# A change to a kernel

A Trainium2 kernel in raw Bass. Each change is traced through the code before it is run; then its result is given, and at the end why.

## The inputs

From the reference program:

~~~python
D_MODEL = 1024
BATCH = 1
SEQ = 1024
DEPTH = 1
DEC_BATCH = 8
DEC_SEQ = 4
PAST_LEN = 4096
PAGE_SIZE = 128
HEAD_DIM = 64
ATT_HEADS = 8
ATT_KV_HEADS = 2
ATT_REP = ATT_HEADS // ATT_KV_HEADS
CMP_BLOCK = 32
CMP_STRIDE = 16
CMP_HIDDEN = 64
SEL_BLOCK = 64
SEL_TOPN = 16
WINDOW = 512
SEL_Q_BLOCK = 64
WIN_Q_BLOCK = 128
N_BUCKETS = 32
MAX_DISTANCE = 128
SSD_HEADS = 8
SSD_HEAD_DIM = 64
SSD_GROUPS = 2
SSD_REP = SSD_HEADS // SSD_GROUPS
SSD_STATE = 64
SSD_CONV = 4
SSD_CHUNK = 128
D_ATT = ATT_HEADS * HEAD_DIM
D_SSD = SSD_HEADS * SSD_HEAD_DIM
D_MIX = D_ATT + D_SSD
D_KV = ATT_KV_HEADS * HEAD_DIM
D_CONV = D_SSD + 2 * SSD_GROUPS * SSD_STATE
D_FF = ((8 * D_MODEL // 3 + 255) // 256) * 256
OFF_KV = D_ATT
OFF_GATE = OFF_KV + 6 * D_KV
OFF_Z = OFF_GATE + 3 * ATT_HEADS
OFF_XBC = OFF_Z + D_SSD
OFF_DT = OFF_XBC + D_CONV
D_IN = OFF_DT + SSD_HEADS
RMS_EPS = 1e-6
SEL_FORCE = 1e30
kernel_name = 'hymba_nsa_ssd_step'
~~~

The reference program's inputs, by name, type and shape:

~~~text
x_prompt: float32 [1, 1024, 1024]
x_sample: float32 [8, 4, 1024]
cache_k_cmp: float32 [1, 320, 128, 2, 64]
cache_v_cmp: float32 [1, 320, 128, 2, 64]
cache_k_sel: float32 [1, 320, 128, 2, 64]
cache_v_sel: float32 [1, 320, 128, 2, 64]
cache_k_win: float32 [1, 8, 512, 2, 64]
cache_v_win: float32 [1, 8, 512, 2, 64]
state_conv: float32 [1, 8, 3, 768]
state_ssm: float32 [1, 8, 8, 64, 64]
page_table: int32 [8, 32]
norm_mix: float32 [1, 1024]
w_in: float32 [1, 1024, 2592]
q_norm: float32 [1, 64]
k_norm: float32 [1, 64]
cmp_pe: float32 [1, 2, 32, 64]
cmp_w1: float32 [1, 2, 32, 64, 64]
cmp_w2: float32 [1, 2, 64, 64]
rel_bias: float32 [32, 8]
conv_w: float32 [1, 4, 768]
conv_b: float32 [1, 768]
dt_bias: float32 [1, 8]
a_log: float32 [1, 8]
d_skip: float32 [1, 8]
ssd_norm: float32 [1, 512]
w_out: float32 [1, 1024, 1024]
norm_ffn: float32 [1, 1024]
w_gate: float32 [1, 1024, 2816]
w_up: float32 [1, 1024, 2816]
w_down: float32 [1, 2816, 1024]
~~~

## The kernel

This version passes the check below. Parts that the changes do not touch are left out, as marked.

~~~python
import math
from collections import deque, namedtuple
from contextlib import ExitStack, contextmanager
import numpy as np
import concourse.bass as bass
from concourse import mybir
from concourse.alu_op_type import AluOpType as ALU
ACT = mybir.ActivationFunctionType
AX = mybir.AxisListType
F32 = mybir.dt.float32
U32 = mybir.dt.uint32
I32 = mybir.dt.int32
P = 128
DM, SEQ, DB, DS, PAST, PAGE = 1024, 1024, 8, 4, 4096, 128
HD, NH, NG, REP = 64, 8, 2, 4
# ... lines 16 to 29 left out
KT = DM // P
TOK = SEQ + NS
# ... lines 32 to 35 left out
HI, LO = 0, 1
TERMS = ((HI, HI), (HI, LO), (LO, HI))
# ... lines 38 to 60 left out
    at, out = 0, []
# ... lines 62 to 123 left out
W_RING, X_RING, EV_RING, RAW_RING = 3, 3, 3, 3
PIECE = TOK // 3
# ... lines 126 to 139 left out
def stage_project(nc, io, m):
# ... lines 141 to 164 left out
    TA, TB, SUMS, SIDE = m.bank[4], m.bank[5], m.bank[6], m.bank[7]
# ... lines 166 to 170 left out
    wp = a("w_in_parts", [P, W_RING, 2, KT, P], F32R)
    sq = a("squares", [P, 2, PIECE])
    rs = a("head_rstd", [P, 2, PIECE])
    early = Region(nc, m.att_end, m.end)
# ... lines 175 to 196 left out
    N_CMP = SEQ // CSTRIDE
# ... lines 198 to 228 left out
    FIRST_WIN = (SEQ - WIN) // P
# ... lines 230 to 233 left out
    with stage(nc, "x_loaded*3 raw_landed*3 first_landed*3 w_first w_hi w_ready x_root x_scaled x_turned u_whole u_hi u_ready projected taken_a "
# ... lines 235 to 269 left out
        with nc.Block() as block:
# ... lines 271 to 389 left out
            def _(pe):
# ... lines 391 to 423 left out
                def turn_back(b, i):
# ... lines 425 to 431 left out
                    lo, hi = back_groups[i]
# ... lines 433 to 443 left out
                def compress(kv):
# ... lines 445 to 452 left out
                    for t in range(CSTRIDE):
                        for g in range(NG):
                            rows_ = slice(64 * g, 64 * g + 64)
                            mm = nc.tensor.matmul((SUMS, SIDE)[g][:, kv * P:kv * P + N_CMP + 2],
# ... lines 457 to 459 left out
                def project_hidden(kv):
                    pe.wait_ge(s.w2_loaded, 32)
                    pe.wait_ge(s.hidden_done, kv + 1)
                    for g in range(NG):
                        at = (2 + kv) * P + g * HD
                        mm = nc.tensor.matmul(SUMS[0:N_CMP, at:at + HD], hid[:, kv, g, :], w2[:, kv, :], start=True, stop=True)
# ... lines 466 to 482 left out
                for i, (b, p) in enumerate(items):
                    if i >= 4:
                        taken(pe, i - 4)
                    for k in range(KT):
# ... lines 487 to 490 left out
                        mm = product(i, k)
# ... lines 492 to 530 left out
            def _(act):
# ... lines 532 to 538 left out
                def u_hi(j):
                    for h in range(2):
                        act.wait_ge(s.u_whole, 2 * j + h + 1)
                        nc.scalar.activation(u[:, HI, 4 * h:4 * h + 4, j * P:j * P + rows[j]],
                                             ut_of(j)[:, 4 * h:4 * h + 4, 0:rows[j]], ACT.Copy).then_inc(s.u_hi, 1)
# ... lines 544 to 604 left out
                def copy_back(b, i):
                    k = n_back[b, i]
                    lo, hi = back_groups[i]
# ... lines 608 to 719 left out
            def _(dve):
# ... lines 721 to 736 left out
                def u_lo(j):
                    r = slice(j * P, j * P + rows[j])
                    for h in range(2):
                        dve.wait_ge(s.u_hi, 2 * j + h + 1)
                        nc.vector.tensor_tensor(u[:, LO, 4 * h:4 * h + 4, r], ut_of(j)[:, 4 * h:4 * h + 4, 0:rows[j]],
                                                u[:, HI, 4 * h:4 * h + 4, r].bitcast(F32), ALU.subtract).then_inc(s.u_ready, 1)
# ... lines 743 to 933 left out
def stage_ssd(nc, io, m):
# ... lines 935 to 977 left out
    with stage(nc, "padded zeroed db_ready sums_ready sums_taken ex_ready s0_turned s0_taken cm_ready cpad_ready diag_ready bm_ready "
# ... lines 979 to 981 left out
        with nc.Block() as block:
# ... lines 983 to 1139 left out
            def _(pool):
# ... lines 1141 to 1155 left out
                def gate(i):
# ... lines 1157 to 1174 left out
            def _(dve):
# ... lines 1176 to 1266 left out
                def finish(i):
                    for g in range(NG):
                        part = out(i)[:, 256 * g:256 * (g + 1)]
# ... lines 1270 to 1299 left out
def stage_prompt_attention(nc, io, m):
# ... lines 1301 to 1306 left out
    SLOTS_P = 4
# ... lines 1308 to 1340 left out
    with stage(nc, "gates_out gates_in tables cmp_loaded q_second q_third q_loaded*4 scored prepared exp_done rated scaled turned copied_v copied_a weighted o_taken dve_c") as s:
        def copied(engine, F):
            engine.wait_ge(s.copied_a if by_act[F] else s.copied_v, copies_before[F])
        with nc.Block() as block:
# ... lines 1345 to 1392 left out
            def _(pe):
                def scores(u, i):
# ... lines 1395 to 1409 left out
                    for h, (a, b) in enumerate(halves(keys)):
                        rows = slice(64 * h, 64 * h + 64)
                        mm = nc.tensor.matmul(m.bank[2 * (n % 2) + h][:, 0:b - a], q[rows, :],
                                              m.kd[rows, branch, g, lo + a:lo + b], start=True, stop=True)
                    if branch == 1:
                        mm = nc.tensor.matmul(m.bank[2 * (n % 2)][:, 384:384 + cmp_keys(t)], q[0:64, :],
                                              m.kcd[0:64, g, 0:cmp_keys(t)], start=True, stop=True)
                    mm.then_inc(s.scored, 1)
                def turn(v, f):
                    t, g, rp = units[v]
                    F = first_fill[v] + f
                    if F >= 3:
                        copied(pe, F - 3)
                    for k, (br, _, col, width) in enumerate(fills(v)[f]):
                        pe.wait_ge(s.scaled, 2 * v + (1 if br == SEL else 2))
                        src = psel if br == SEL else pwc
                        for r in range(2):
                            x = nc.tensor.transpose(m.bank[4 + F % 3][0:width, (2 * k + r) * P:(2 * k + r + 1) * P],
                                                    src[:, v % RING_P, r, col:col + width], c("ident"))
                    x.then_inc(s.turned, 1)
                def weigh(v, f):
                    t, g, rp = units[v]
                    F = first_fill[v] + f
# ... lines 1433 to 1435 left out
                    for k, (br, kt, col, width) in enumerate(fills(v)[f]):
                        x = (m.vc[0:width, g * HD:(g + 1) * HD] if br == CMP else
                             m.v[:, kt, 0 if br == SEL else 1, g * HD:(g + 1) * HD])
                        for r in range(2):
                            mm = nc.tensor.matmul(m.bank[7][64 * r:64 * r + 64, 0:P], x, pt[0:width, F % SLOTS_P, k, r, :],
# ... lines 1441 to 1455 left out
            def copy(engine, v, f):
                F = first_fill[v] + f
                engine.wait_ge(s.turned, F + 1)
                if F >= SLOTS_P:
                    engine.wait_ge(s.weighted, F - SLOTS_P + 1)
                widths = [x[3] for x in fills(v)[f]]
                dst, src = pt[:, F % SLOTS_P, :, :, :], m.bank[4 + F % 3][:, :].rearrange("p (k r q) -> p k r q", k=2, r=2)
                whole = sum(1 for x in widths if x == P)
                parts = [(dst[:, 0:whole, :, :], src[:, 0:whole, :, :])] if whole else []
                if whole < len(widths):
                    parts.append((dst[0:widths[-1], whole, :, :], src[0:widths[-1], whole, :, :]))
                for to, have in parts:
                    x = nc.scalar.activation(to, have, ACT.Copy) if by_act[F] else nc.vector.tensor_copy(to, have)
                x.then_inc(s.copied_a if by_act[F] else s.copied_v, 1)
# ... lines 1470 to 1499 left out
            def _(pool):
                for u in range(U):
                    t, g, rp = units[u]
                    gate = lambda r, br: m.gates[:, t, 3 * head(u, r) + br:3 * head(u, r) + br + 1]
# ... lines 1504 to 1514 left out
            def _(dve):
# ... lines 1516 to 1566 left out
                for u in range(U + BEHIND):
                    for i in range(4):
                        if u < U:
                            prepare(u, i)
                        if u >= BEHIND:
                            for f in share(u - BEHIND, i):
                                F = first_fill[u - BEHIND] + f
# ... lines 1574 to 1587 left out
def sample_order():
# ... lines 1589 to 1592 left out
    weights = lambda hb: [("weights", hb, i) for i in range(10)]
# ... lines 1594 to 1629 left out
def sample_attention(nc, io, m, w):
    c = m.c
    order, chunks = sample_order(), sample_chunks()
    at = {fill: f for f, fill in enumerate(order)}
# ... lines 1634 to 1648 left out
    with stage(nc, "turned copied_v copied_a used grouped win_k_in win_v_in shifted added hidden_done projected "
# ... lines 1650 to 1652 left out
        def copied(engine, f):
# ... lines 1654 to 1661 left out
        with nc.Block() as block:
# ... lines 1663 to 1712 left out
            def _(pe):
                def turn(f):
                    if f >= n_fills:
                        return
                    if f >= 3:
                        copied(pe, f - 3)
                    kind, hb, i = order[f][:3]
                    if kind == "comp":
                        u, q = hb, i
                        G = 2 * u + q // 4
                        pe.wait_ge(s.grouped, 2 * G + 2)
                        pieces = [(w.xr[:, G % 2, h, g * 512 + (q % 4) * P:g * 512 + (q % 4 + 1) * P], P)
                                  for g in range(NG) for h in range(2)]
                    elif kind == "keys":
                        h, sg, b = i // 4, i % 4, order[f][3]
                        chunk = ("keys", hb, h, sg // 2, b)
                        chunk_here(pe, chunk)
                        pieces = [(ring(chunk)[:, ((4 * sg + k) % 8) * P:((4 * sg + k) % 8 + 1) * P], P) for k in range(4)]
                    elif kind == "kc":
                        pe.wait_ge(s.k_normed, hb + 1)
                        pieces = [(w.kraw[:, hb, (4 * i + j) * P:(4 * i + j + 1) * P], P) for j in range(4)]
                    elif kind == "win":
                        pe.wait_ge(s.win_k_in, 16 * (hb + 1))
                        pieces = [(w.wk[:, i, j * P:(j + 1) * P], P) for j in range(4)]
                    elif i < 8:
                        pe.wait_ge(s.s_exp, 4 * hb + i // 2 + 1)
                        pieces = [(w.ss[:, DS + (4 * i + k) * P:DS + (4 * i + k + 1) * P], P) for k in range(4)]
                    elif i == 8:
                        pe.wait_ge(s.c_weights, hb + 1)
                        pe.wait_ge(s.w_exp, hb + 1)
                        pieces = [(w.pc[:, 0:P], P), (w.pc[:, P:2 * P], P), (w.sw[:, 0:P], P), (w.sw[:, P:2 * P], P)]
                    else:
                        pieces = [(w.sw[:, 2 * P:3 * P], P), (w.sw[:, 3 * P:4 * P], P), (w.sw[:, WIN:WIN + DS], DS),
                                  (w.ss[:, 0:DS], DS)]
                    for k, (src, width) in enumerate(pieces):
                        x = nc.tensor.transpose(m.bank[3 + f % 3][0:width, k * P:(k + 1) * P], src, c("ident"))
                    x.then_inc(s.turned, 1)
                def compress(f, u, q):
# ... lines 1751 to 1758 left out
                    mm = nc.tensor.matmul(m.bank[u % 2][:, :], m.cmp.w1[:, u % 2, q, :, :].rearrange("p j h -> p (j h)"),
                                          w.fill[:, f % SLOTS, :], start=(q == 0), stop=(q == 7))
                    mm.then_inc(s.used, 1)
                def project(u):
# ... lines 1763 to 1765 left out
                    for h in range(2):
                        for g in range(NG):
                            mm = nc.tensor.matmul(m.bank[2][:, (2 * h + g) * HD:(2 * h + g + 1) * HD],
# ... lines 1769 to 1771 left out
                def score_compressed(f, hb):
# ... lines 1773 to 1776 left out
                    for b in range(B4):
                        mm = nc.tensor.matmul(m.bank[6][32 * b:32 * b + 32, 0:255], w.q[:, hb, b, :],
                                              w.kcT[:, b * 256:b * 256 + 255], start=True, stop=True)
                    mm.then_inc(s.used, 2)
                    for br, keys in enumerate((m.ksTs, m.kwTs)):
                        for b in range(B4):
                            t0 = (hb * B4 + b) * DS
                            mm = nc.tensor.matmul(m.bank[6][32 * b:32 * b + 32, 256 + DS * br:256 + DS * (br + 1)],
# ... lines 1785 to 1790 left out
                def score(f, hb, j):
# ... lines 1792 to 1799 left out
                    for b in range(B4):
                        mm = nc.tensor.matmul(m.bank[(j + 1) % 2][32 * b:32 * b + 32, :], w.q[:, hb, b, :],
                                              w.fill[:, (f - 3 + b) % SLOTS, :], start=True, stop=True)
                    mm.then_inc(s.used, 4)
                def score_window(f, hb):
# ... lines 1805 to 1807 left out
                    for b in range(B4):
                        mm = nc.tensor.matmul(m.bank[1][32 * b:32 * b + 32, :], w.q[:, hb, b, :],
                                              w.fill[:, (f - 3 + b) % SLOTS, :], start=True, stop=True)
                    mm.then_inc(s.used, 4)
# ... lines 1812 to 1819 left out
                def weigh(f, hb, i):
# ... lines 1821 to 1830 left out
                    for k in range(4):
# ... lines 1832 to 1834 left out
                        for b in range(B4):
                            mm = nc.tensor.matmul(m.bank[bank][32 * b:32 * b + 32, col:col + P],
                                                  pt[0:rows, k, 32 * b:32 * b + 32], value(hb, b, n),
                                                  start=n in (0, 32, 34), stop=n in (39, 33, 38))
                    mm.then_inc(s.used, 1)
# ... lines 1840 to 1858 left out
            def copy(engine, f):
                kind, hb, i = order[f][:3]
                engine.wait_ge(s.turned, f + 1)
                if f >= SLOTS:
                    engine.wait_ge(s.used, f - SLOTS + 1)
                bank = m.bank[3 + f % 3]
                dst = w.kcT[:, 512 * i:512 * (i + 1)] if kind == "kc" else w.fill[:, f % SLOTS, :]
                parts = [(dst, bank[:, :])]
                if kind == "weights" and i == 9:
                    parts = [(dst[:, 0:256], bank[:, 0:256]), (dst[0:DS, 256:512], bank[0:DS, 256:512])]
                for to, src in parts:
                    if ACT_FILLS[f]:
                        x = nc.scalar.activation(to, src, ACT.Copy)
                    else:
                        x = nc.vector.tensor_copy(to, src)
                x.then_inc(s.copied_a if ACT_FILLS[f] else s.copied_v, 1)
            def weights_turned(engine, i):
                engine.wait_ge(s.turned, at["weights", 0, i] + 1)
            @block.scalar
            def _(act):
                chain = Chain(act, s.act_c)
                def shift(u):
# ... lines 1881 to 1883 left out
                    nc.scalar.activation(w.up[:, :, :], m.bank[u % 2][CHID:P, :].rearrange("p (g n) -> p g n", g=NG),
                                         ACT.Copy).then_inc(s.shifted, 1)
# ... lines 1886 to 1900 left out
                def compressed_exp(hb):
# ... lines 1902 to 1904 left out
                    nc.scalar.activation(w.pc[:, 0:255], m.bank[6][:, 0:255], ACT.Exp, bias=w.nm[:, hb, 0:1],
                                         accum_out=w.sum[:, hb, 0:1]).then_inc(s.c_exp, 1)
                def raw_scores(hb, j):
# ... lines 1908 to 1910 left out
                    nc.scalar.activation(w.ss[:, DS + j * 512:DS + (j + 1) * 512], m.bank[(j + 1) % 2][:, :],
                                         ACT.Copy).then_inc(s.raw_taken, 1)
                def window_exp(hb):
                    act.wait_ge(s.w_ready, hb + 1)
                    nc.scalar.activation(w.sw[:, :], w.sw[:, :], ACT.Exp, bias=w.nm[:, hb, 1:2],
                                         accum_out=w.sum[:, hb, 1:2]).then_inc(s.w_exp, 1)
                def scores_exp(hb, e):
                    act.wait_ge(s.s_ready, hb + 1)
                    part = w.ss[:, (DS + 1024 * e if e else 0):DS + 1024 * (e + 1)]
                    nc.scalar.activation(part, part, ACT.Exp, bias=w.nm[:, hb, 2:3],
                                         accum_out=w.sum[:, hb, 2 + e:3 + e]).then_inc(s.s_exp, 1)
# ... lines 1922 to 1944 left out
            def _(dve):
# ... lines 1946 to 2054 left out
                def combine(hb):
                    used(dve, "weights", hb, 9)
                    o = w.os[:, hb, :]
                    chain(nc.vector.tensor_scalar(o, m.bank[6][:, 0:P], m.gate_rows[:, hb, 0:1], None, ALU.mult))
                    chain(nc.vector.scalar_tensor_tensor(o, m.bank[6][:, P:2 * P], w.rs[:, hb, 2:3], o, ALU.mult, ALU.add))
                    nc.vector.scalar_tensor_tensor(o, m.bank[7][:, 0:P], w.rs[:, hb, 1:2], o, ALU.mult,
                                                   ALU.add).then_inc(s.o_ready, 1)
# ... lines 2062 to 2135 left out
    w.sum = sb("row_sums_s", [P, 2, 7])
# ... lines 2137 to 2141 left out
def stage_finish_mixer(nc, io, m):
# ... lines 2143 to 2160 left out
    with stage(nc, "o_loaded x_loaded*3 w_loaded*8 w_hi w_split turned mT_hi mT_ready mixed h_ready h_stored h_normed "
                   "h_turned u_whole u_sum u_hi u_split h_root h_rstd act_c h_early") as s:
        with nc.Block() as block:
# ... lines 2164 to 2189 left out
            def _(act):
                chain = Chain(act, s.act_c)
                def mix_hi(j):
                    for h in range(2):
# ... lines 2194 to 2197 left out
                        nc.scalar.activation(mT[:, j % 2, HI, 4 * h:4 * h + 4, 0:rows[j]], mixed_T(j, h),
                                             ACT.Copy).then_inc(s.mT_hi, 1)
# ... lines 2200 to 2206 left out
                for k in range(KT):
                    act.wait_ge(s.w_loaded[k], 16)
                    nc.scalar.activation(wo[:, HI, k, :], raw[:, k, :], ACT.Copy).then_inc(s.w_hi, 1)
                for j in range(n + 1):
                    if j + 1 < n:
                        mix_hi(j + 1)
                    if j >= 1:
                        i = j - 1
                        statistics(i)
                        for p in {5: range(7)}.get(i, ()):
                            act.wait_ge(s.u_sum, 5)
                            x_hi = m.u[0, PRODUCTS[p], HI]
                            nc.scalar.activation(x_hi[:, :, :], m.u_whole[0, PRODUCTS[p]][:, :, :], ACT.Copy).then_inc(s.u_hi, 1)
            @block.tensor
            def _(pe):
                def turn(src, r, banks, sem, first=0):
                    for k in range(first, KT):
                        i = nc.tensor.transpose(m.bank[banks[k // 4]][:, (k % 4) * P:(k % 4) * P + r],
                                                src[:, k * P:(k + 1) * P], c("ident")[0:r, 0:r])
                        if k % 4 == 3:
                            i.then_inc(sem, 1)
# ... lines 2228 to 2233 left out
                def turn_h(j):
                    pe.wait_ge(s.h_normed, j + 1)
                    if j >= 1:
                        pe.wait_ge(s.u_whole, 2 * j)
                    turn(x[0:rows[j], j % 3, :], rows[j], (4, 5), s.h_turned)
                turn_mix(0)
                for j in range(n):
# ... lines 2241 to 2246 left out
                    for h in range(2):
                        for k in range(KT):
                            if j == 0 and h == 0:
                                pe.wait_ge(s.w_split, k + 1)
                            for a, b in TERMS:
                                mm = nc.tensor.matmul(m.bank[2 * (j % 2) + h][0:r, :], mT[:, j % 2, a, k, 0:r],
                                                      wo[:, b, k, h * 512:(h + 1) * 512],
                                                      start=(k == 0 and (a, b) == TERMS[0]),
                                                      stop=(k == KT - 1 and (a, b) == TERMS[-1]))
                        mm.then_inc(s.mixed, 1)
# ... lines 2257 to 2260 left out
            def _(dve):
                def mix_lo(j):
                    for h in range(2):
                        dve.wait_ge(s.mT_hi, 2 * j + h + 1)
                        nc.vector.tensor_tensor(mT[:, j % 2, LO, 4 * h:4 * h + 4, 0:rows[j]], mixed_T(j, h),
                                                mT[:, j % 2, HI, 4 * h:4 * h + 4, 0:rows[j]].bitcast(F32),
                                                ALU.subtract).then_inc(s.mT_ready, 1)
                mix_lo(0)
                for k in range(KT):
                    dve.wait_ge(s.w_hi, k + 1)
                    nc.vector.tensor_tensor(wo[:, LO, k, :], raw[:, k, :], wo[:, HI, k, :].bitcast(F32),
                                            ALU.subtract).then_inc(s.w_split, 1)
                for j in range(n + 1):
                    if j + 1 < n:
                        mix_lo(j + 1)
                    if j >= 1:
# ... lines 2277 to 2279 left out
                        for h in range(2):
                            dve.wait_ge(s.mixed, 2 * i + h + 1)
                            part = m.mix[0:r, i, h * 512:(h + 1) * 512]
                            nc.vector.tensor_tensor(part, m.bank[2 * (i % 2) + h][0:r, :],
# ... lines 2284 to 2289 left out
                        for h in range(2):
# ... lines 2291 to 2293 left out
                            for q in range(i * P // QUARTER, (i * P + r - 1) // QUARTER + 1):
                                t0, t1 = max(i * P, q * QUARTER), min(i * P + r, (q + 1) * QUARTER)
                                x_part = nc.vector.tensor_tensor(
                                    m.u_whole[q // 2, U_WHOLE[h, q % 2]][:, :, t0 - q * QUARTER:t1 - q * QUARTER],
                                    four(m.bank[4 + h], r)[:, :, t0 - i * P:t1 - i * P],
                                    m.gffn[:, 4 * h:4 * h + 4].unsqueeze(2).broadcast_to([P, 4, t1 - t0]), ALU.mult)
                            x_part.then_inc(s.u_whole, 1)
                        if i == 4:
                            dve.wait_ge(s.u_whole, 2 * i + 2)
                        for k in {4: range(5)}.get(i, ()):
                            p, a, b, op = U_SUMS[k]
                            if k >= 3:
                                dve.wait_ge(s.u_sum, k)
                            nc.vector.tensor_tensor(m.u_whole[0, p][:, :, :], m.u_whole[0, a][:, :, :], m.u_whole[0, b][:, :, :],
                                                    op).then_inc(s.u_sum, 1)
                        for p in {5: range(3), 6: range(3, 7)}.get(i, ()):
                            dve.wait_ge(s.u_hi, p + 1)
                            lo = m.u[0, PRODUCTS[p], LO]
                            nc.vector.tensor_tensor(lo[:, :, :], m.u_whole[0, PRODUCTS[p]][:, :, :], m.u[0, PRODUCTS[p], HI][:, :, :].bitcast(F32),
                                                    ALU.subtract).then_inc(s.u_split, 1)
FT = DFF // P
QUARTER = TOK // 4
PRODUCTS = (1, 3, 5, 4, 2, 6, 7)
U_WHOLE = {(0, 0): 2, (0, 1): 6, (1, 0): 7, (1, 1): 5}
U_SUMS = ((1, 2, 5, ALU.add), (3, 6, 5, ALU.subtract), (4, 7, 2, ALU.subtract), (6, 2, 6, ALU.add), (7, 7, 5, ALU.add))
W_SUMS = {1: ((0, 0), (1, 1), ALU.add), 5: ((0, 0), (0, 1), ALU.add), 2: ((1, 0), (1, 1), ALU.add),
          6: ((1, 0), (0, 0), ALU.subtract), 7: ((0, 1), (1, 1), ALU.subtract)}
SUM_AT = {i: k + 1 for k, (i, _, _, _) in enumerate(U_SUMS)}
# ... lines 2322 to 2325 left out
def place_token_sums(nc, m, u0, u1_low, u1, u1_last):
    kh = KT // 2
    size = kh * QUARTER * 4
    m.u, m.u_whole = {}, {}
    def put(tg, i, part, offset):
        m.u[tg, i, part] = nc.alloc_sbuf_tensor_at(f"u_sum_{tg}_{i}_{part}", [P, kh, QUARTER], F32R, offset=offset)
        if part == LO:
            m.u_whole[tg, i] = nc.alloc_sbuf_tensor_at(f"u_whole_{tg}_{i}", [P, kh, QUARTER], F32, offset=offset)
    for k, i in enumerate(range(1, 8)):
        for part in (HI, LO):
            put(0, i, part, u0 + (2 * k + part) * size)
    for k, i in enumerate((2, 5, 6)):
        put(1, i, LO, u1_low + k * size)
    rest = [(i, part) for i in range(1, 8) for part in (HI, LO) if not (part == LO and i in (2, 5, 6, 7))]
    for k, (i, part) in enumerate(rest):
        put(1, i, part, u1 + k * size)
    put(1, 7, LO, u1_last)
def opening(t):
    return t[0] is None and t[1] == 0
def stage_ffn_up(nc, io, m):
# ... lines 2346 to 2352 left out
             io.w_up.rearrange("o (c p) (f q) -> p (o c) f q", p=P, q=2 * P)]
    kh = KT // 2
    mid = Region(nc, m.u1_end, m.mix_start)
    top = Region(nc, m.gate_raw_end, m.end)
    up_raw = top("w_up_raw", [P, KT, 2 * P])
    raw = [m.gate_raw, up_raw]
    wp, w_whole = {}, {}
    for n in range(14):
        region = mid if n < 11 else top
        w_whole[n // 7, n % 7] = nc.alloc_sbuf_tensor_at(f"w_whole_{n}", [P, kh, P], F32, offset=region.at + kh * P * 4)
        wp[n // 7, n % 7] = region(f"w_sum_{n}", [P, 2, kh, P], F32R)
    low = Region(nc, m.base_start, m.base_end)
    d1, d2 = low("one_less_five", [P, QUARTER]), low("one_less_two", [P, QUARTER])
    e = mid("silu_gate", [P, 2, 2, 2 * QUARTER])
    s5, s2 = mid("five", [P, QUARTER]), mid("two", [P, QUARTER])
    c12, c21 = low("c_12", [P, QUARTER]), low("c_21", [P, QUARTER])
    pairs = FT // 2
# ... lines 2370 to 2376 stand in the diff
    def whole_w(side, p):
        return w_whole[side, p][:, :, :]
    def at(t, mul, add):
# ... lines 2380 to 2385 stand in the diff
            turn((t, 1), True)
        turn((None, last), False)
    with stage(nc, "landed*2 w_sum w_hi w_split u_sum u_hi u_split m_done copied c_done silu_done g_ready") as s:
        with nc.Block() as block:
            @block.sync
            def _(sp):
                def load(t, side):
                    sp.dma_start(raw[side][:, :, :], sides[side][:, :, t, :].rearrange("p c o q -> p (c o) q")
                                 ).then_inc(s.landed[side], 16)
                def store(t, tg):
                    sp.wait_ge(s.g_ready, at(t, 8, 4 * tg + 8))
                    f = slice(2 * t[1], 2 * t[1] + 2) if t[0] is None else bass.ds(t[0] * 2 + 2 * t[1], 2)
                    sp.dma_start(m.g_dram[:, f, 2 * QUARTER * tg:2 * QUARTER * (tg + 1)],
                                 e[:, tg, :, :]).then_inc(m.g_stored[tg], 16)
                def turn(t, more):
                    if more:
                        following = slice(t[1] + 1, t[1] + 2) if t[0] is None else bass.ds(t[0] + t[1] + 1, 1)
                        sp.wait_ge(s.w_split, at(t, 14, 7))
                        load(following, 0)
                        sp.wait_ge(s.w_split, at(t, 14, 14))
                        load(following, 1)
                    store(t, 0)
                    if not more:
                        sp.wait_ge(s.m_done, 28 * pairs - 7)
                        for q in range(G_RING):
                            g, x = TOGETHER[q]
                            sp.dma_start(m.g_rows[:, q, :, :], m.g_dram[:, 2 * g:2 * g + 2, x * P:(x + 1) * P]
                                         ).then_inc(m.g_landed[q], 16)
                        for f in range(W_EARLY):
                            sp.dma_start(m.w_down_whole[f][:, :], wd[:, f, :]).then_inc(m.w_landed[f], 16)
                    else:
                        store(t, 1)
                load(slice(0, 1), 1)
                over_pairs(sp, turn)
            @block.scalar
            def _(act):
                def hi(t, side, p):
                    i = PRODUCTS[p]
                    if i in W_PLAIN:
                        if side == 0 and opening(t):
# ... lines 2426 to 2432 stand in the diff
                    else:
# ... lines 2434 to 2477 stand in the diff
                act.wait_ge(s.g_ready, 8 * pairs + 4)
# ... lines 2479 to 2502 stand in the diff
                    a, b, op = W_SUMS[PRODUCTS[p]]
                    if side == 0 and opening(t):
                        dve.wait_ge(m.gate_in, 16)
# ... lines 2506 to 2512 stand in the diff
                    dve.wait_ge(s.w_hi, at(t, 14, 7 * side + p + 1))
                    src = piece(side, W_PLAIN[i]) if i in W_PLAIN else whole_w(side, p)
                    nc.vector.tensor_tensor(wp[side, p][:, LO, :, :], src, wp[side, p][:, HI, :, :].bitcast(F32),
                                            ALU.subtract).then_inc(s.w_split, 1)
                def weights(t, side):
                    return [lambda f=f, p=p: f(t, side, p) for f, p in
                            ((w_sum, 0), (w_sum, 2), (w_lo, 0), (w_lo, 1), (w_sum, 4), (w_lo, 2), (w_lo, 3),
                             (w_sum, 5), (w_sum, 6), (w_lo, 4), (w_lo, 5), (w_lo, 6))]
                def u_sum(k):
                    i, a, b, op = U_SUMS[k]
                    if k >= 3:
                        dve.wait_ge(s.u_sum, k)
                    nc.vector.tensor_tensor(m.u_whole[1, i][:, :, :], m.u_whole[1, a][:, :, :], m.u_whole[1, b][:, :, :],
                                            op).then_inc(s.u_sum, 1)
                def u_lo(p):
                    i = PRODUCTS[p]
# ... lines 2529 to 2537 stand in the diff
                        for step in work[n]:
                            step()
                    def combine(out, x, y, op):
                        nc.vector.tensor_tensor(out, x, y, op).then_inc(s.c_done, 1)
                    def times(n, i, j, x):
                        g = e[:, tg, i, j * QUARTER:(j + 1) * QUARTER]
                        done(n)
# ... lines 2545 to 2567 stand in the diff
                        times(4, 1, 0, c21[:, :])
# ... lines 2569 to 2593 stand in the diff
                    f()
                over_pairs(dve, turn)
def stage_ffn_down(nc, io, m):
    NC, GR, RG, RR = 512, 2, 4, G_RING
    NGR = FT // GR
    N = 2 * NGR
    sb = Region(nc, m.w_down_at, m.end)
    gr, wlo = m.g_rows, m.w_down_lo
    whi = sb("w_down_hi", [P, FT, DM], F32R)
    gp = sb("g_parts", [P, RG, 2, GR, P], F32R)
    y = sb("y_tile", [P, 2, DM])
    wd = io.w_down.rearrange("o (f p) n -> p (o f) n", p=P)
    yp = io.y_prompt.rearrange("o (n p) c -> p (o n) c", p=P)
    hp = io.h_dram[0:SEQ, :].rearrange("(n p) c -> p n c", p=P)
    ysm = io.y_sample.rearrange("b t c -> (b t) c")
    trips = NT // 2 - 1
    in_turn = [(g, x) for x in range(2) for g in range(NGR)]
# ... lines 2611 to 2613 left out
    with stage(nc, "w_hi w_split g_hi g_split used h_loaded*2 y_ready stored*2") as s:
        def rounds(engine, body):
            body(None, 0, TOGETHER)
            with engine.Fori(0, trips) as t:
                body(t, 1, in_turn)
            body(None, trips + 1, [(g, 0) for g in range(NGR)])
        def value(t, n, mul, add):
            return mul * n + add if t is None else t * mul + (mul * n + add)
        def tile(t, n, x):
            sample = t is None and n == trips + 1
            j = value(t, n, 2, x)
            rows = NS if sample else P
            only = slice(j, j + 1) if t is None else bass.ds(j, 1)
            tokens = slice(SEQ, TOK) if sample else slice(j * P, (j + 1) * P) if t is None else bass.ds(t * (2 * P) + (2 * n + x) * P, P)
            return named(x=x, rows=rows, tokens=tokens, h=io.h_dram[SEQ:TOK, :] if sample else hp[:, only, :],
                         y=ysm if sample else yp[:, only, :], banks=(0, 1) if t is None and n == 0 and x == 0 else (4 + 2 * x, 5 + 2 * x))
# ... lines 2630 to 2636 left out
        with nc.Block() as block:
# ... lines 2638 to 2642 left out
            def _(sp):
# ... lines 2644 to 2652 left out
                def body(t, n, groups):
                    first, last = n == 0, n == trips + 1
                    for q, (g, x) in enumerate(groups):
                        i = tile(t, n, x)
                        if first and q < RR:
                            continue
# ... lines 2659 to 2671 left out
                        if not first and not last and q == 17:
# ... lines 2673 to 2682 left out
            def _(act):
                def body(t, n, groups):
                    for q, (g, x) in enumerate(groups):
                        i = tile(t, n, x)
                        if n == 0 and (g, 0) == (g, x):
                            for f in range(g * GR, (g + 1) * GR):
# ... lines 2689 to 2691 left out
                                nc.scalar.activation(whi[:, f, :], m.w_down_whole[f][:, :], ACT.Copy).then_inc(s.w_hi, 1)
                        landed(act, t, n, q)
                        free(act, s.used, t, n, q, RG)
                        nc.scalar.activation(gp[:, q % RG, HI, :, 0:i.rows], gr[:, q % RR, :, 0:i.rows],
                                             ACT.Copy).then_inc(s.g_hi, 1)
                rounds(act, body)
            @block.tensor
            def _(pe):
                def body(t, n, groups):
                    for q, (g, x) in enumerate(groups):
                        i = tile(t, n, x)
                        if n == 0 and x == 0:
                            pe.wait_ge(s.w_split, (g + 1) * GR)
                        pe.wait_ge(s.g_split, value(t, n, N, q + 1))
                        if g == 0 and n >= 1:
                            pe.wait_ge(s.y_ready, 14 if t is None else t * 4 + 2 * x + 2)
                        for k in range(GR):
                            f = g * GR + k
                            for h in range(2):
                                for pa, pb in TERMS:
                                    mm = nc.tensor.matmul(m.bank[i.banks[h]][0:i.rows, :], gp[:, q % RG, pa, k, 0:i.rows],
# ... lines 2713 to 2715 left out
                        mm.then_inc(s.used, 1)
                rounds(pe, body)
            @block.vector
            def _(dve):
                def take(t, n, x, q):
# ... lines 2721 to 2723 left out
                    for h in range(2):
                        part = y[0:i.rows, x, h * NC:(h + 1) * NC]
                        nc.vector.tensor_tensor(part, m.bank[i.banks[h]][0:i.rows, :], part, ALU.add).then_inc(s.y_ready, 1)
                def body(t, n, groups):
                    for q, (g, x) in enumerate(groups):
                        i = tile(t, n, x)
                        if n == 0 and x == 0:
                            for f in range(g * GR, (g + 1) * GR):
                                dve.wait_ge(s.w_hi, f + 1)
                                nc.vector.tensor_tensor(wlo[:, f, :], m.w_down_whole[f][:, :], whi[:, f, :].bitcast(F32),
                                                        ALU.subtract).then_inc(s.w_split, 1)
                        dve.wait_ge(s.g_hi, value(t, n, N, q + 1))
                        nc.vector.tensor_tensor(gp[:, q % RG, LO, :, 0:i.rows], gr[:, q % RR, :, 0:i.rows],
                                                gp[:, q % RG, HI, :, 0:i.rows].bitcast(F32), ALU.subtract).then_inc(s.g_split, 1)
# ... lines 2738 to 2747 left out
        self.nc, self.at, self.end = nc, start, end
# ... lines 2749 to 2756 left out
        self.psum = nc.alloc_psum_tensor("banks", [P, 8 * 512], F32)
        self.bank = [self.psum[:, i * 512:(i + 1) * 512] for i in range(8)]
# ... lines 2759 to 2852 left out
~~~

## The check

Each version is built for the chip and then run in the instruction-level simulator with its race detector on. The run must end, and the outputs must be finite and agree with the reference within bounds. A version can fail by a data race, a semaphore race, a deadlock, NaN or inf, wrong values, a read of memory that it has not written, or a refusal by the build. The simulator fills memory that was never written with NaN and refuses most reads of bytes that still belong to an earlier tile. The race detector takes semaphore waits and drains, with what follows from them, as order. Queue order serves between TensorE's matmuls and transposes, except in the row-tile case below; on another engine it does not order a compute instruction's write after an earlier compute instruction's read, whatever the distance. It also counts as data races, when nothing orders them, two engines on one PSUM bank and 32-partition quadrant, reads included; two matmuls from different row tiles of one tiling mode into one bank and quadrant; and two Pool instructions in which different Q7 cores both read or both write the same 16 partitions, the cores being counted from each operand's start partition. A wait on an engine's compute instruction covers its earlier compute instructions. Most reads of SBUF or PSUM bytes last written under another tensor's name are refused, padding included.

## Change 1, to the kernel above

~~~diff
--- before.py
+++ after.py
@@ -2370,7 +2370,7 @@
     last = pairs - 1
     banks = ({1: 0, 3: 1, 5: 2, 4: 3, 2: 4, 6: 5, 7: 6}, {1: 7, 3: 2, 5: 0, 4: 3, 2: 1, 6: 4, 7: 5})
     needs = ({1: 10, 3: 11, 5: 14, 4: 13, 2: 15, 6: 16, 7: 8}, {1: 3, 3: 10, 5: 11, 4: 13, 2: 14, 6: 11, 7: 15})
-    bank = lambda tg, i: m.bank[banks[tg][i]][:, 0:QUARTER]
+    bank = lambda pos, i: m.bank[banks[pos % 2][i]][:, 0:QUARTER]
     def piece(side, f_k):
         f, k = f_k
         return raw[side][:, kh * k:kh * k + kh, f * P:(f + 1) * P]
@@ -2380,6 +2380,12 @@
         reg, off = t
         v = off * mul + add
         return v if reg is None else reg * mul + v
+    def sets(t):
+        order = ((0, 0), (1, 0), (0, 1), (1, 1)) if opening(t) else ((0, 0), (0, 1), (1, 0), (1, 1))
+        return [(pos, side, tg) for pos, (side, tg) in enumerate(order)]
+    def slot_free(t, side, p):
+        last = 2 if side == 0 and t[0] is None and t[1] == 1 else 2 * side + 1
+        return at(t, 28, 7 * last - 28 + p + 1)
     def over_pairs(engine, turn):
         turn((None, 0), True)
         with engine.Fori(0, pairs - 2) as t:
@@ -2426,7 +2432,7 @@
                             act.wait_ge(m.gate_in, 16)
                         if not opening(t):
                             act.wait_ge(s.landed[side], at(t, 16, 16 * side))
-                            act.wait_ge(s.m_done, at(t, 28, 14 * side - 21 + p + 1))
+                            act.wait_ge(s.m_done, slot_free(t, side, p))
                         elif side == 1:
                             act.wait_ge(s.landed[side], 16)
                         src = piece(side, W_PLAIN[i])
@@ -2434,44 +2440,38 @@
                         act.wait_ge(s.w_sum, at(t, 10, 5 * side + [q for q in PRODUCTS if q in W_SUMS].index(i) + 1))
                         src = whole_w(side, p)
                     nc.scalar.activation(wp[side, p][:, HI, :, :], src, ACT.Copy).then_inc(s.w_hi, 1)
-                def copy(t, side, tg, i):
+                def copy(t, pos, i):
                     n = 3 if i == 5 else 5
-                    act.wait_ge(s.m_done, at(t, 28, 14 * side + 7 * tg + n))
-                    act.wait_ge(s.c_done, at(t, 32, 16 * side + 8 * tg + (10 if i == 5 else 12)))
-                    nc.scalar.activation((s5 if i == 5 else s2)[:, :], bank(tg, i), ACT.Copy).then_inc(s.copied, 1)
-                def silu(t, tg):
-                    act.wait_ge(s.c_done, at(t, 32, 16 + 8 * tg + 8))
+                    act.wait_ge(s.m_done, at(t, 28, 7 * pos + n))
+                    act.wait_ge(s.c_done, at(t, 32, 8 * pos + (10 if i == 5 else 12)))
+                    nc.scalar.activation((s5 if i == 5 else s2)[:, :], bank(pos, i), ACT.Copy).then_inc(s.copied, 1)
+                def silu(t, pos, tg):
+                    act.wait_ge(s.c_done, at(t, 32, 16 + 8 * pos + 8))
                     nc.scalar.activation(e[:, tg, :, :], e[:, tg, :, :], ACT.Silu).then_inc(s.silu_done, 1)
-                def first_gate(t):
-                    for tg in range(2):
-                        copy(t, 0, tg, 5)
-                        copy(t, 0, tg, 2)
-                        if tg == 0:
-                            for i in PRODUCTS:
-                                if i in SUM_AT:
-                                    act.wait_ge(s.u_sum, SUM_AT[i])
-                                nc.scalar.activation(m.u[1, i, HI][:, :, :], m.u_whole[1, i][:, :, :],
-                                                     ACT.Copy).then_inc(s.u_hi, 1)
-                    for p in range(4):
-                        hi(t, 1, p)
-                    silu(t, 0)
-                    for p in range(4, 7):
-                        hi(t, 1, p)
-                    silu(t, 1)
+                def u_hi(i):
+                    if i in SUM_AT:
+                        act.wait_ge(s.u_sum, SUM_AT[i])
+                    nc.scalar.activation(m.u[1, i, HI][:, :, :], m.u_whole[1, i][:, :, :], ACT.Copy).then_inc(s.u_hi, 1)
                 def turn(t, more):
-                    for side in range(2):
-                        if side == 0 and opening(t):
-                            first_gate(t)
-                            continue
-                        for tg in range(2):
-                            early, late = ((0, 1), (2, 3)) if tg == 0 else ((4,), (5, 6))
-                            for ps, i in ((early, 5), (late, 2)):
-                                if side == 0 or more:
-                                    for p in ps:
-                                        hi(t if side == 0 else (t[0], t[1] + 1), 1 - side, p)
-                                copy(t, side, tg, i)
-                            if side == 0:
-                                silu(t, tg)
+                    for pos, side, tg in sets(t):
+                        second = opening(t) and pos == 1
+                        early, late = ((0, 1), (2, 3)) if tg == 0 else ((4,), (5, 6))
+                        makes = 1 - side
+                        if opening(t):
+                            early, late = (((0, 1), (2, 3)), ((), ()), ((), ()), ((0, 1), (2, 3)))[pos]
+                        for ps, i in ((early, 5), (late, 2)):
+                            if side == 0 or more:
+                                for p in ps:
+                                    hi(t if side == 0 else (t[0], t[1] + 1), makes, p)
+                            copy(t, pos, i)
+                            if second:
+                                for x in PRODUCTS[:2] if i == 5 else PRODUCTS[2:]:
+                                    u_hi(x)
+                        if side == 0:
+                            silu(t, pos, tg)
+                        if opening(t) and pos in (0, 3):
+                            for p in (4, 5, 6):
+                                hi(t if pos == 0 else (None, 1), makes, p)
                 for p in range(7):
                     hi((None, 0), 0, p)
                 over_pairs(act, turn)
@@ -2479,24 +2479,21 @@
                 act.dma_start(m.g_dram[:, FT - 2:FT, 2 * QUARTER:4 * QUARTER], e[:, 1, :, :]).then_inc(m.g_stored[1], 16)
             @block.tensor
             def _(pe):
-                def turn(t):
-                    for side in range(2):
-                        for tg in range(2):
-                            for p, i in enumerate(PRODUCTS):
-                                if tg == 0:
-                                    pe.wait_ge(s.w_split, t * 14 + 7 * side + p + 1)
-                                elif side == 0:
-                                    pe.wait_ge(s.u_split, p + 1)
-                                pe.wait_ge(s.c_done, t * 32 + 16 * side + 8 * tg + needs[tg][i])
-                                for k in range(kh):
-                                    for a, b in TERMS:
-                                        mm = nc.tensor.matmul(bank(tg, i), wp[side, p][:, a, k, :], m.u[tg, i, b][:, k, :],
-                                                              start=(k == 0 and (a, b) == TERMS[0]),
-                                                              stop=(k == kh - 1 and (a, b) == TERMS[-1]))
-                                mm.then_inc(s.m_done, 1)
-                with pe.Fori(0, last) as t:
-                    turn(t)
-                turn(last)
+                def turn(t, more):
+                    for pos, side, tg in sets(t):
+                        for p, i in enumerate(PRODUCTS):
+                            if tg == 0:
+                                pe.wait_ge(s.w_split, at(t, 14, 7 * side + p + 1))
+                            elif side == 0 and opening(t):
+                                pe.wait_ge(s.u_split, p + 1)
+                            pe.wait_ge(s.c_done, at(t, 32, 8 * pos + needs[pos % 2][i]))
+                            for k in range(kh):
+                                for a, b in TERMS:
+                                    mm = nc.tensor.matmul(bank(pos, i), wp[side, p][:, a, k, :], m.u[tg, i, b][:, k, :],
+                                                          start=(k == 0 and (a, b) == TERMS[0]),
+                                                          stop=(k == kh - 1 and (a, b) == TERMS[-1]))
+                            mm.then_inc(s.m_done, 1)
+                over_pairs(pe, turn)
             @block.vector
             def _(dve):
                 def w_sum(t, side, p):
@@ -2506,7 +2503,7 @@
                     else:
                         dve.wait_ge(s.landed[side], at(t, 16, 16 * side))
                     if not opening(t):
-                        dve.wait_ge(s.m_done, at(t, 28, 14 * side - 21 + p + 1))
+                        dve.wait_ge(s.m_done, slot_free(t, side, p))
                     nc.vector.tensor_tensor(whole_w(side, p), piece(side, a), piece(side, b), op).then_inc(s.w_sum, 1)
                 def w_lo(t, side, p):
                     i = PRODUCTS[p]
@@ -2529,9 +2526,9 @@
                     dve.wait_ge(s.u_hi, p + 1)
                     nc.vector.tensor_tensor(m.u[1, i, LO][:, :, :], m.u_whole[1, i][:, :, :],
                                             m.u[1, i, HI][:, :, :].bitcast(F32), ALU.subtract).then_inc(s.u_split, 1)
-                def one_set(t, side, tg, work):
-                    base = lambda n: at(t, 32, 16 + 16 * side + 8 * tg + n)
-                    multiplied = lambda n: dve.wait_ge(s.m_done, at(t, 28, 14 * side + 7 * tg + n))
+                def one_set(t, pos, side, tg, work):
+                    base = lambda n: at(t, 32, 16 + 8 * pos + n)
+                    multiplied = lambda n: dve.wait_ge(s.m_done, at(t, 28, 7 * pos + n))
                     done = lambda n: dve.wait_ge(s.c_done, base(n))
                     scaled = lambda n: dve.wait_ge(s.g_ready, at(t, 8, 4 * tg + 4 + n))
                     def do(n):
@@ -2545,23 +2542,23 @@
                         nc.vector.tensor_tensor(g, g, x, ALU.mult).then_inc(s.g_ready, 1)
                     part = lambda i, j: e[:, tg, i, j * QUARTER:(j + 1) * QUARTER]
                     gate = side == 0
-                    copied = lambda n: dve.wait_ge(s.copied, at(t, 8, 4 * side + 2 * tg + n))
+                    copied = lambda n: dve.wait_ge(s.copied, at(t, 8, 2 * pos + n))
                     do(0)
                     copied(1)
                     if gate and not opening(t):
                         dve.wait_ge(m.g_stored[tg], at(t, 16, 0))
                     done(0)
-                    dve.wait_ge(s.g_ready, at(t, 8, 4) if gate else at(t, 8, 4 * tg + 4))
-                    combine(d1[:, :], bank(tg, 1), s5[:, :], ALU.subtract)
-                    combine(part(0, 1) if gate else c12[:, :], bank(tg, 3), s5[:, :], ALU.add)
+                    dve.wait_ge(s.g_ready, at(t, 8, 4 * sum(1 for q, x, _ in sets(t) if q < pos and x) + 4))
+                    combine(d1[:, :], bank(pos, 1), s5[:, :], ALU.subtract)
+                    combine(part(0, 1) if gate else c12[:, :], bank(pos, 3), s5[:, :], ALU.add)
                     do(1)
                     copied(2)
-                    combine(d2[:, :], bank(tg, 1), s2[:, :], ALU.subtract)
-                    combine(part(1, 0) if gate else c21[:, :], bank(tg, 4), s2[:, :], ALU.add)
+                    combine(d2[:, :], bank(pos, 1), s2[:, :], ALU.subtract)
+                    combine(part(1, 0) if gate else c21[:, :], bank(pos, 4), s2[:, :], ALU.add)
                     done(1)
-                    combine(d1[:, :], d1[:, :], bank(tg, 4), ALU.add)
+                    combine(d1[:, :], d1[:, :], bank(pos, 4), ALU.add)
                     done(3)
-                    combine(d2[:, :], d2[:, :], bank(tg, 3), ALU.add)
+                    combine(d2[:, :], d2[:, :], bank(pos, 3), ALU.add)
                     if not gate:
                         dve.wait_ge(s.silu_done, at(t, 2, tg + 1))
                         times(2, 0, 1, c12[:, :])
@@ -2569,25 +2566,27 @@
                     do(2)
                     multiplied(6)
                     done(6)
-                    combine(part(1, 1) if gate else d2[:, :], d2[:, :], bank(tg, 6), ALU.add)
+                    combine(part(1, 1) if gate else d2[:, :], d2[:, :], bank(pos, 6), ALU.add)
                     do(3)
                     multiplied(7)
-                    combine(part(0, 0) if gate else d1[:, :], d1[:, :], bank(tg, 7), ALU.add)
+                    combine(part(0, 0) if gate else d1[:, :], d1[:, :], bank(pos, 7), ALU.add)
                     if not gate:
                         times(7, 1, 1, d2[:, :])
                         times(8, 0, 0, d1[:, :])
                     do(4)
                 def turn(t, more):
-                    for side in range(2):
-                        w = []
-                        if side == 0 or more:
-                            w = weights(t if side == 0 else (t[0], t[1] + 1), 1 - side)
-                        plans = [w[:4], w[4:5], w[5:6], w[6:7], []], [w[7:9], w[9:10], w[10:11], w[11:], []]
-                        if side == 0 and opening(t):
-                            us, ul = [lambda k=k: u_sum(k) for k in range(5)], [lambda p=p: u_lo(p) for p in range(7)]
-                            plans = [[], us[:2], us[2:4], us[4:], []], [ul[:3], ul[3:5], ul[5:], [], w]
-                        for tg in range(2):
-                            one_set(t, side, tg, plans[tg])
+                    w = [weights(t if side == 0 else (t[0], t[1] + 1), 1 - side) if side == 0 or more else [] for side in range(2)]
+                    plans = {(side, tg): ([w[side][:4], w[side][4:5], w[side][5:6], w[side][6:7], []] if tg == 0 else
+                                          [w[side][7:9], w[side][9:10], w[side][10:11], w[side][11:], []])
+                             for side in range(2) for tg in range(2)}
+                    if opening(t):
+                        us, ul = [lambda k=k: u_sum(k) for k in range(5)], [lambda p=p: u_lo(p) for p in range(7)]
+                        plans = {(0, 0): [w[0][:4], w[0][4:5], w[0][5:6], w[0][6:7], w[0][7:]],
+                                 (1, 0): [us[:2], us[2:4], us[4:], ul[:1], ul[1:3]],
+                                 (0, 1): [[], ul[3:5], ul[5:], [], []],
+                                 (1, 1): [w[1][:4], w[1][4:6], w[1][6:9], w[1][9:10], w[1][10:]]}
+                    for pos, side, tg in sets(t):
+                        one_set(t, pos, side, tg, plans[side, tg])
                 nc.vector.memset(d1[:, 0:1], 0.0).then_inc(s.c_done, 16)
                 nc.vector.memset(d2[:, 0:1], 0.0).then_inc(s.g_ready, 4)
                 for f in weights((None, 0), 0):
~~~

### Trace

1. Hunks in order.
- `bank` now indexes `banks[pos % 2]`.
- `sets(t)` gives the set order. The opening turn runs (gate,0), (up,0), (gate,1), (up,1); the others keep (gate,0), (gate,1), (up,0), (up,1).
- `slot_free` replaces the `m_done` value that guards reuse of a `wp` slot.
- ACT: `copy` and `silu` count by `pos`. `first_gate` is gone; `u_hi` moves to opening pos 1, and `hi` for side 1 moves to pos 0.
- PE: `over_pairs` replaces its own loop, and the `u_split` wait stays only in the opening gate.
- DVE: `one_set` counts by `pos`, the `g_ready` wait counts earlier up sets, and the opening plans are new. No buffer or semaphore is added.

2. PSUM reuse. Does reordering break the `needs` table? Every set makes eight `combine` calls in the same bank order, whether gate or up. The initial `c_done` is 16, so the set at pos starts from 16+8·pos, and `at(t, 32, 8 * pos + needs[pos % 2][i])` names combines of the set just before. At opening pos 1: product 3 into bank 2 waits 18 (combine 2, after s5 was used); product 5 into bank 0 waits 19 (combine 3, the last reader of product 1); product 4 into bank 3 waits 21 (combine 5); product 2 into bank 1 waits 22; product 7 into bank 5 waits 23. At pos 2 the largest is 16+16 = 32, exactly the end of pos 1. Parity still alternates across turns, pos 3 to pos 0. ACT's bank reads precede the named combines, because those read `s5` and `s2` after `copied`. No bank conflict arises here.

3. Copies. `copy` waits `m_done` 7·pos+3 or +5 and `c_done` 8·pos+10 or +12, the previous set's second and fourth combines, the readers of `s5` and `s2`. DVE waits `copied` at 2·pos+n; ACT makes two per set, eight per turn. The counts agree.

4. `d1`, `d2`, `c12`, `c21`. At opening pos 2 a gate follows an up set, and the up set's `times(7)` and `times(8)` read `d2` and `d1`. Is the gate's `combine(d1...)` held? `sum(1 for q, x, _ in sets(t) if q < pos and x)` gives 1, so the wait is `g_ready` >= 8: initial 4 plus four `times` of pos 1. That covers the reads. Pos 1 waits 4, pos 3 waits 8. Normal turns give offsets 4, 4, 4, 8, as before. `c12` written in pos 3 is behind the same 8.

5. `e` and silu. `silu` at pos 0 waits `c_done` 24, at pos 2 it waits 40; both equal the last combine of that gate. Up tg 0 waits `silu_done` 1, up tg 1 waits 2, matching ACT's order. SP's `store(t, tg)` waits `g_ready` 8, then 12: the ends of pos 1 and pos 3. The next gate's write of `e` waits `g_stored[tg]` 16. This holds.

6. Opening pos 0, can it lock? DVE `do(0)`: `w_sum` 0, 2, `w_lo` 0, 1. ACT does `hi` 0, 1 before copy 5, needing the first `w_sum` and `landed[1]` 16. DVE then does `w_sum` 4. ACT does `hi` 2, 3, then copy 2. DVE does `w_lo` 2, then 3, then combine 8, then `w_sum` 5, 6 and `w_lo` 4. ACT's `silu` needs 24, already reachable, then `hi` 4, 5, 6. PE pos 1 needs `w_split` 8 to 14, all made within pos 0. It moves on.

7. Opening pos 1, `u_sum`/`u_hi`/`u_lo`. DVE `do(0)` makes sums 0, 1. ACT does copy 5 (`m_done` 10, `c_done` 18), then `u_hi(1)` and `u_hi(3)` wait `u_sum` 1, 2. DVE `do(1)` makes sums 2, 3; ACT copy 2, then products 5, 4, 2, 6, 7 wait up to `u_sum` 5. Sum 4 is in `do(2)`, after `times(2)` and `times(4)`, which need only silu of pos 0. No cycle.

8. `u_whole` shares bytes with `LO`. Does `u_lo(2)`, writing `u_whole[1,5]`, run unordered after sum 4 read it? Its own wait is `u_hi` >= 3, which implies only sum 2. But it stands in `do(4)` of pos 1, after `times(7, 1, 1, d2[:, :])`, whose `done(7)` waits on combine 7, issued after sum 4. That covers the read. `u_lo(0)` in `do(3)` writes the bytes of product 1, which only `u_hi` reads and `u_hi` >= 1 covers. `u_lo(4)`, writing product 2's bytes, comes in pos 2, later still. Sums 3 and 4 overwrite 6 and 7 behind `u_sum` >= 3 and 4. Ordered.

9. Opening pos 2. PE products 0 to 2 need `u_split` 1 to 3, made by pos 1's `do(3)` and `do(4)`, so copy 5 (`m_done` 17) is reachable before DVE's `copied(1)` blocks. `do(1)` gives `u_lo` 3, 4, enough for copy 2 at `m_done` 19. `do(2)` gives 5, 6 before `multiplied(6)`. No deadlock. Later tg 1 sets on PE need no `u_split` wait, since all 7 were already awaited on that queue.

10. `slot_free`. `wp[0]` is last read in the opening at pos 2. For (None,1), side 0: last = 2, so 28+14−28+p+1 = 15+p, the (p+1)th product of pos 2. For side 1 of pair 1: 28+21−28+p+1 = 22+p, pos 3. For pair 2 side 0, t = (reg,2) with reg 0: 56+7−28+p+1 = 36+p, pair 1's pos 1. Those callers have `t[0]` not None, so the special case does not leak. The last pair has t[1] = 10. Correct.

11. Opening pos 3. DVE: `w_sum` 0, 2, `w_lo` 0, 1 pair with ACT `hi` 0, 1 of (None,1); `w_hi` 15, 16. `do(1)`: `w_sum` 4, `w_lo` 2 with `hi` 2 issued after copy 5, already awaited by `copied(1)`. `do(2)`: `w_lo` 3, `w_sum` 5, 6. `do(3)`: `w_lo` 4, whose `hi` 4 follows copy 2. The rest follow. `landed[0]` 16 comes from SP after `w_split` 7; `landed[1]` 32 is asked only in turn 1. SP's loads precede its stores, and raw reuse waits `w_split` 7 and 14, in the unchanged order of splits.

12. PE loop and a middle turn. FT = 22, pairs = 11: opening, nine trips of `pe.Fori` with `t = (reg, 1)`, last. In trip reg = 4 (pair 5), pos 2 waits `w_split` 70+7+p+1 and `c_done` 160+16+`needs`; ACT's and DVE's plans equal the old ones. In the last turn `w[1]` is empty and SP's `m_done` 301 still means pos 2 done. Names and operands are legal and keep their memories; no new space is taken.

13. Weighing. No fault was found in order, counts or progress. The riskiest new access is `u_lo(2)` overwriting `u_whole[1,5]` after sum 4, closed by `done(7)` in `times(7, 1, 1, d2[:, :])`; next is the (None,1) slot write, closed by `last = 2`. The forecast is a pass.

Verdict before the run: it passes the check (chance of passing: 93 in 100).

### Result

The version passed the check. It also gave the right result on a Trainium2 chip.

## Why change 1 passed

A near version deadlocked:

~~~text
DeadlockException: Deadlock detected!
simulate(): machine quiescent with 35 timeline(s) still parked — deadlock:
  core 0 I-14600: parked on SemWait { wait: SyncWait { sync_type: semaphore, id: 206, ant_name: Some("g_ready_0"), wait_mode: sem_ge_imm, wait_value: Some(12), wait_reg: None }, receive_overhead_ns: 0 }
  core 0 I-14749: parked on SemWait { wait: SyncWait { sync_type: semaphore, id: 215, ant_name: Some("w_sum_0"), wait_mode: sem_ge_imm, wait_value: Some(14), wait_reg: None }, receive_overhead_ns: 8 }
[cut]
~~~

From that version to this one:

~~~diff
--- before.py
+++ after.py
@@ -2459,5 +2459,5 @@
                         makes = 1 - side
                         if opening(t):
-                            early, late = (((0, 1), (2, 3)), ((), ()), ((), ()), ((0, 1, 2, 3), (4, 5, 6)))[pos]
+                            early, late = (((0, 1), (2, 3)), ((), ()), ((), ()), ((0, 1), (2, 3)))[pos]
                         for ps, i in ((early, 5), (late, 2)):
                             if side == 0 or more:
@@ -2470,7 +2470,7 @@
                         if side == 0:
                             silu(t, pos, tg)
-                        if opening(t) and pos == 0:
+                        if opening(t) and pos in (0, 3):
                             for p in (4, 5, 6):
-                                hi(t, 1, p)
+                                hi(t if pos == 0 else (None, 1), makes, p)
                 for p in range(7):
                     hi((None, 0), 0, p)
~~~

The easiest place to break is the opening turn's last set, pos 3, where ACT makes pair 1's side-0 HI parts while DVE makes the sums they need. DVE's plan there is `w[1][:4], w[1][4:6], w[1][6:9]`. `w_sum` 0, 2 and 4 (counts 11, 12, 13) come before `copied(2)`; `w_sum` 5 and 6 (counts 14, 15) come in `do(2)`, behind it. So copy 2 must not follow a `hi` that needs count 14.

This version keeps `((0, 1), (2, 3))` at pos 3 and makes 4, 5, 6 after both copies, under `pos in (0, 3)`. `hi` 2 needs 12; `hi` 3 is product 4, which has no entry in `W_SUMS`.

The near version put `(4, 5, 6)` ahead of copy 2. There `hi` 5 (product 6) waits `w_sum` 14, DVE waits in `copied(2)` for copy 2, and copy 2 stands behind `hi` 5 on ACT. The message shows `w_sum_0` parked at 14, likely that `hi`, and `g_ready_0` parked at 12, likely `store(t, 1)`, a consequence since pos 3's `times` never finish. The rule comes from the code: each engine blocks at its own wait, so a copy awaited before a sum cannot stand behind that sum's consumer.

The trace in hindsight. Step 11 decided it: it set `w_sum` 5, 6 in `do(2)` and `hi` 4 after copy 2, though "The rest follow" left counts 14 and 15 unwritten.

False: step 2, "names combines of the set just before": `needs` 3 (odd sets, product 1) and 8 (even sets, product 7) reach two sets back, e.g. 27 at pos 3 is combine 3 of pos 1. Step 7, "which need only silu of pos 0": `times` also waits `done(2)` and `done(4)`. Step 8, "implies only sum 2": in its zero-based count, `u_sum` >= 2 means sums 0 and 1. Step 8, "which only `u_hi` reads": `u_lo` reads those bytes too.

The pass settles the order and progress doubts for the run.

To carry over. When sets are reordered across engines, list for each copy that one engine awaits every instruction queued before it on the other, and check that none needs a count made only after that wait.
